# Input modulation for the high part moved into the Scalar engine's activation, with the Vector engine's modulation and low-part passes regrouped

A Trainium2 kernel in raw Bass, reviewed for correctness before it was run.

## The reference

~~~python
import math
import jax, jax.numpy as jnp
from jax import lax
import numpy as np
D_MODEL = 2048
BATCH = 1
SEQ = 128
DEPTH = 1
DEC_BATCH = 1
DEC_SEQ = 512
PAST_LEN = 128
GRID_W = 64
RET_HEADS = 8
RET_DK = 128
RET_DV = 128
D_RET = RET_HEADS * RET_DV
HG_HEADS = 8
HG_DK = 128
HG_DV = 128
D_HG = HG_HEADS * HG_DV
D_MIX = D_RET + D_HG
N_IN_PARTS = 9
D_IN = N_IN_PARTS * 1024
CHUNK = 64
ROPE_BASE = 10000.0
EPS = 1e-6
kernel_name = 'bidir_retention_hgrn2_hybrid_step'
F32 = jnp.float32
def rms_norm(x, w=None):
    xf = x.astype(F32)
    y = xf * lax.rsqrt(jnp.mean(xf * xf, axis=-1, keepdims=True) + EPS)
    if w is not None:
        y = y * w.astype(F32)
    return y.astype(x.dtype)
def axial_rope(x, row, col):
    half = x.shape[-1] // 2
    nf = half // 2
    freqs = ROPE_BASE ** (-jnp.arange(nf, dtype=F32) / nf)
    def rot(xp, pos):
        ang = pos[:, None] * freqs[None, :]
        cos, sin = jnp.cos(ang), jnp.sin(ang)
        x1, x2 = xp[..., :nf], xp[..., nf:]
        return jnp.concatenate([x1 * cos - x2 * sin, x1 * sin + x2 * cos], axis=-1)
    return jnp.concatenate([rot(x[..., :half], row), rot(x[..., half:], col)], axis=-1)
def to_chunks(t):
    b, h, l, d = t.shape
    return t.reshape(b, h, l // CHUNK, CHUNK, d).transpose(2, 0, 1, 3, 4)
def from_chunks(t):
    n, b, h, c, d = t.shape
    return t.transpose(1, 2, 0, 3, 4).reshape(b, h, n * c, d)
def retention_scan(q, k, v, log_gamma, s0):
    idx = jnp.arange(CHUNK, dtype=F32)
    rel = idx[:, None] - idx[None, :]
    lg = log_gamma.astype(F32)
    intra = jnp.where(rel >= 0, jnp.exp(lg[:, None, None] * jnp.maximum(rel, 0.0)), 0.0)
    q_dec = jnp.exp(lg[:, None] * (idx + 1.0))[:, :, None]
    k_dec = jnp.exp(lg[:, None] * (CHUNK - 1.0 - idx))[:, :, None]
    c_dec = jnp.exp(lg * CHUNK)[:, None, None]
    def step(s, qkv):
        qc, kc, vc = qkv
        scores = jnp.einsum('bhid,bhjd->bhij', qc, kc) * intra
        o = (jnp.einsum('bhij,bhjv->bhiv', scores, vc)
             + jnp.einsum('bhid,bhdv->bhiv', qc * q_dec, s))
        s = s * c_dec + jnp.einsum('bhjd,bhjv->bhdv', kc * k_dec, vc)
        return s, o
    s_fin, o = lax.scan(step, s0.astype(F32), (to_chunks(q), to_chunks(k), to_chunks(v)))
    return from_chunks(o), s_fin
def hgrn2_scan(q, k, v, log_f, s0):
    idx = jnp.arange(CHUNK)
    causal = (idx[:, None] >= idx[None, :])[None, None, :, :, None]
    def step(s, inp):
        qc, kc, vc, lfc = inp
        b = jnp.cumsum(lfc, axis=-2)
        diff = b[:, :, :, None, :] - b[:, :, None, :, :]
        decay = jnp.exp(jnp.where(causal, diff, -jnp.inf))
        scores = jnp.einsum('bhid,bhjd,bhijd->bhij', qc, kc, decay)
        o = (jnp.einsum('bhij,bhjv->bhiv', scores, vc)
             + jnp.einsum('bhid,bhdv->bhiv', qc * jnp.exp(b), s))
        b_last = b[:, :, -1:, :]
        s = (jnp.exp(b_last[:, :, 0, :])[..., None] * s
             + jnp.einsum('bhjd,bhjv->bhdv', kc * jnp.exp(b_last - b), vc))
        return s, o
    s_fin, o = lax.scan(step, s0.astype(F32),
                        (to_chunks(q), to_chunks(k), to_chunks(v), to_chunks(log_f)))
    return from_chunks(o), s_fin
def _flip(t):
    return jnp.flip(t, axis=2)
def hybrid_layer(x, mod, norm_w, w_in, w_out, ret_log_gamma, hg_lb, hg_norm_w, states, pos):
    bsz, seqlen, _ = x.shape
    shift, scale, gate = jnp.split(mod, 3, axis=-1)
    h = rms_norm(x, norm_w)
    h = h * (1.0 + scale[:, None, :]) + shift[:, None, :]
    proj = h @ w_in
    rq, rk, rv, rg, hq, hf_f, hf_b, hi, hg = jnp.split(proj, N_IN_PARTS, axis=-1)
    def heads(t, n):
        return t.astype(F32).reshape(bsz, seqlen, n, -1).transpose(0, 2, 1, 3)
    def merge(t):
        return t.transpose(0, 2, 1, 3).reshape(bsz, seqlen, -1)
    s_rf0, s_rb0, s_hf0, s_hb0 = states
    q_r = heads(rq, RET_HEADS)
    k_r = heads(rk, RET_HEADS) * (RET_DK ** -0.5)
    v_r = heads(rv, RET_HEADS)
    if pos is not None:
        q_r = axial_rope(q_r, pos[0], pos[1])
        k_r = axial_rope(k_r, pos[0], pos[1])
    o_rf, s_rf = retention_scan(q_r, k_r, v_r, ret_log_gamma[0], s_rf0)
    o_rb, s_rb = retention_scan(_flip(q_r), _flip(k_r), _flip(v_r), ret_log_gamma[1], s_rb0)
    o_r = merge(rms_norm(o_rf + _flip(o_rb))) * jax.nn.silu(rg)
    def forget(z, lb):
        f = lb[None, None, :] + (1.0 - lb[None, None, :]) * jax.nn.sigmoid(z.astype(F32))
        return heads(jnp.log(f), HG_HEADS), heads(1.0 - f, HG_HEADS)
    q_h = heads(hq, HG_HEADS)
    v_h = heads(hi, HG_HEADS)
    lf_f, k_f = forget(hf_f, hg_lb[0])
    lf_b, k_b = forget(hf_b, hg_lb[1])
    o_hf, s_hf = hgrn2_scan(q_h, k_f, v_h, lf_f, s_hf0)
    o_hb, s_hb = hgrn2_scan(_flip(q_h), _flip(k_b), _flip(v_h), _flip(lf_b), s_hb0)
    o_h = merge(rms_norm(o_hf + _flip(o_hb), hg_norm_w)) * jax.nn.silu(hg)
    out = jnp.concatenate([o_r, o_h], axis=-1).astype(x.dtype) @ w_out
    x = x + (gate[:, None, :] * out).astype(x.dtype)
    return x, (s_rf, s_rb, s_hf, s_hb)
def setup_inputs(seed: int = 0) -> dict:
    key = jax.random.key(seed)
    ks = jax.random.split(key, 20)
    nrm = jax.random.normal
    state_ret_shape = (DEC_BATCH, DEPTH, RET_HEADS, RET_DK, RET_DV)
    state_hg_shape = (DEC_BATCH, DEPTH, HG_HEADS, HG_DK, HG_DV)
    base_decay = jnp.log(2.0 ** (-5.0 - jnp.arange(RET_HEADS, dtype=F32)))
    return {
        'x_prompt': nrm(ks[0], (BATCH, SEQ, D_MODEL), F32),
        'x_sample': nrm(ks[1], (DEC_BATCH, DEC_SEQ, D_MODEL), F32),
        'state_ret_fwd': nrm(ks[2], state_ret_shape, F32),
        'state_ret_bwd': nrm(ks[3], state_ret_shape, F32),
        'state_hgrn_fwd': nrm(ks[4], state_hg_shape, F32),
        'state_hgrn_bwd': nrm(ks[5], state_hg_shape, F32),
        'c': nrm(ks[6], (DEC_BATCH, D_MODEL), F32),
        'c_ctx': nrm(ks[7], (D_MODEL,), F32),
        'norm_w': 1.0 + 0.02 * nrm(ks[8], (DEPTH, D_MODEL), F32),
        'w_ada': 0.5 * D_MODEL ** -0.5 * nrm(ks[9], (DEPTH, D_MODEL, 3 * D_MODEL), F32),
        'b_ada': 0.02 * nrm(ks[10], (DEPTH, 3 * D_MODEL), F32),
        'w_in': D_MODEL ** -0.5 * nrm(ks[11], (DEPTH, D_MODEL, D_IN), F32),
        'ret_decay': base_decay[None, None, :] + 0.1 * nrm(ks[12], (DEPTH, 2, RET_HEADS), F32),
        'hg_lower_bounds': 0.1 * nrm(ks[13], (2, DEPTH + 1, D_HG), F32),
        'hg_norm_w': 1.0 + 0.02 * nrm(ks[14], (DEPTH, HG_DV), F32),
        'w_out': D_MIX ** -0.5 * nrm(ks[15], (DEPTH, D_MIX, D_MODEL), F32),
        'final_norm_w': 1.0 + 0.02 * nrm(ks[16], (D_MODEL,), F32),
    }
def reference(x_prompt, x_sample, state_ret_fwd, state_ret_bwd, state_hgrn_fwd, state_hgrn_bwd,
              c, c_ctx, norm_w, w_ada, b_ada, w_in, ret_decay, hg_lower_bounds, hg_norm_w,
              w_out, final_norm_w):
    lb_all = jnp.cumsum(jax.nn.softmax(hg_lower_bounds.astype(F32), axis=1), axis=1)
    n_lat = x_sample.shape[1]
    rows = n_lat // GRID_W
    row = jnp.repeat(jnp.arange(rows, dtype=F32), GRID_W)
    col = jnp.tile(jnp.arange(GRID_W, dtype=F32), rows)
    xp = x_prompt
    bp = x_prompt.shape[0]
    zr = jnp.zeros((bp, RET_HEADS, RET_DK, RET_DV), F32)
    zh = jnp.zeros((bp, HG_HEADS, HG_DK, HG_DV), F32)
    st_rf, st_rb, st_hf, st_hb = [], [], [], []
    for l in range(DEPTH):
        log_gamma = jnp.log1p(-jnp.exp(ret_decay[l].astype(F32)))
        mod_ctx = jax.nn.silu(c_ctx)[None, :] @ w_ada[l] + b_ada[l]
        xp, (s_rf, s_rb, s_hf, s_hb) = hybrid_layer(
            xp, mod_ctx, norm_w[l], w_in[l], w_out[l], log_gamma, lb_all[:, l],
            hg_norm_w[l], (zr, zr, zh, zh), None)
        st_rf.append(s_rf); st_rb.append(s_rb); st_hf.append(s_hf); st_hb.append(s_hb)
    new_ret_fwd = jnp.stack(st_rf, axis=1).astype(x_prompt.dtype)
    new_ret_bwd = jnp.stack(st_rb, axis=1).astype(x_prompt.dtype)
    new_hgrn_fwd = jnp.stack(st_hf, axis=1).astype(x_prompt.dtype)
    new_hgrn_bwd = jnp.stack(st_hb, axis=1).astype(x_prompt.dtype)
    y_prompt = rms_norm(xp, final_norm_w)
    xs = x_sample
    for l in range(DEPTH):
        log_gamma = jnp.log1p(-jnp.exp(ret_decay[l].astype(F32)))
        mod_lat = jax.nn.silu(c) @ w_ada[l] + b_ada[l]
        xs, _ = hybrid_layer(
            xs, mod_lat, norm_w[l], w_in[l], w_out[l], log_gamma, lb_all[:, l], hg_norm_w[l],
            (state_ret_fwd[:, l], state_ret_bwd[:, l], state_hgrn_fwd[:, l], state_hgrn_bwd[:, l]),
            (row, col))
    y_sample = rms_norm(xs, final_norm_w)
    return (y_prompt, y_sample, new_ret_fwd, new_ret_bwd, new_hgrn_fwd, new_hgrn_bwd)
_drawn_inputs = setup_inputs
def setup_inputs(seed=0):
    import zlib
    import numpy as np
    out = dict(_drawn_inputs(seed))
    spreads = {}
    factors = {'state_hgrn_fwd': 5.947, 'state_hgrn_bwd': 6.983, 'hg_norm_w': 8.0, 'final_norm_w': 2.905}
    for name, (base, spread) in spreads.items():
        noise = np.random.default_rng([zlib.crc32(name.encode()), seed]).standard_normal(out[name].shape)
        drawn = base * np.exp(spread * noise) if base else spread * noise
        out[name] = __import__('jax').numpy.asarray(drawn.astype(out[name].dtype))
    for name, factor in factors.items():
        out[name] = (out[name] * factor).astype(out[name].dtype)
    return out
~~~

## The kernel before

This version passed the check below.

Parts that the change does not touch are left out, as marked.

~~~python
from contextlib import ExitStack
import concourse.bass as bass
from concourse import mybir
P = 128
D_MODEL = 2048
KT = D_MODEL // P
CTX, LAT = 128, 512
T = CTX + LAT
TILES = T // P
HALF = T // 2
HEADS = 8
PARTS = 9
HEAD_COLS = HEADS * P
COLUMN_PARTS = (0, 1, 5, 6, 4)
TOKEN_PARTS = (2, 3, 7, 8)
COLUMN_CHUNKS = 2 * len(COLUMN_PARTS)
GROUP_PARTS = (5, 6, 0, 1)
GROUP_BANKS = (2, 3, 0, 1)
QUERY_CHUNKS = 2
CHUNKS = 2 * PARTS
KC = KT // 2
CHUNK_COLS = KC * P
WIDE = 512
WK = CHUNK_COLS // WIDE
WCHUNKS = KT // WK
EARLY = 3
QUAD = P // 4
QUARTERS = 4
ADA_GROUPS = 2 * QUARTERS
ADA_COLS = D_MODEL // QUARTERS
ADA_K = KT // QUARTERS
ADA_ROWS = 4
GROUP_CHUNKS = KT // ADA_ROWS
ADA_CHUNKS = ADA_GROUPS * GROUP_CHUNKS
ADA_SLOTS = 4
ADA_TILE = ADA_COLS // 4
X_SPANS = ((0, 4), (4, 8), (8, 12), (12, 14), (14, 16))
X_LOADS = len(X_SPANS)
SQUARES = 4
GATE_BLOCKS, GATE_SLOTS = 4, 2
GATE_FROM = 2
GATE_PLACES = (2, 3, 5, 7, 9, 12, 14, 15)
GATE_LOADS = (3, 4, 6, 8, 9, 11, 13, 16)
GATE_CHUNKS = len(GATE_PLACES)
GATE_K = KT // GATE_CHUNKS
GATE_STEPS = 2 * KT
GATE_HALF = WIDE // 2
WARM = 12
PE_SQUARES = (1, 3, 5, 7, 9, 11, 15)
DVE_SQUARES = (0, 2, 4, 6, 8, 10, 12, 13, 14)
VECS = 6 * HEADS + P + 3 * KT
OUT_BLOCKS = D_MODEL // WIDE
FIRST_PASS, RESIDENT, TOGETHER = OUT_BLOCKS * WCHUNKS, 2, 4
OUT_CHUNKS = FIRST_PASS + WCHUNKS - RESIDENT
LEFT = (D_MODEL - WIDE) // 2
LEVELS = 7
PRODUCTS = LEVELS + 1
DK_SCALE = float(P) ** -0.5
EPS = 1e-6
GRID_W = 64
ROTARY = P // 4
ROPE_BASE = 10000.0
# ... lines 63 to 65 left out
ALU = mybir.AluOpType
ACT = mybir.ActivationFunctionType
AX_X = mybir.AxisListType.X
C_IDENT, C_POS = 0, P
C_ONES = P + 4
C_SEL = C_ONES + P
NSTART = C_SEL + QUAD
C_COS = NSTART
C_SIN = C_COS + LAT
C_REL = C_SIN + LAT
REL = P
C_MASK = C_REL + REL
C_RESET = C_MASK + LEVELS * P
NCONST = C_RESET + T
def layer(nc, x_prompt, x_sample, s_ret_f, s_ret_b, s_hg_f, s_hg_b, c, c_ctx,
# ... lines 81 to 83 left out
    with ctx:
        def sb(name, shape, dt=F32):
            return ctx.enter_context(nc.sbuf_tensor(name, shape, dt))
        class Signal:
            def __init__(self, name, each=1):
                self.sem, self.each = ctx.enter_context(nc.semaphore(name)), each
# ... lines 90 to 94 left out
        con = sb("con", [P, NCONST])
        hT_hi = sb("hT_hi", [P, KT, T], F32R)
        hT_lo = sb("hT_lo", [P, KT, T], F32R)
        w_hi = sb("w_hi", [P, 2, CHUNK_COLS], F32R)
        w_lo = sb("w_lo", [P, 2, CHUNK_COLS], F32R)
        SMALL = 470 + P + 4 * TILES + 3 * KT
        small = sb("small", [P, SMALL])
        AREA = 24832
# ... lines 103 to 107 left out
        ps = ctx.enter_context(nc.psum_tensor("ps", [P, 8, 512], F32))
        gate_dram = nc.dram_tensor("gate_scratch", (GATE_BLOCKS, 2 * 2, GATE_HALF), F32).ap()
        o_hi_dram = nc.dram_tensor("o_hi_scratch", (2 * HEADS, P, T), F32).ap()
        o_lo_dram = nc.dram_tensor("o_lo_scratch", (2 * HEADS, P, T), F32).ap()
# ... lines 112 to 147 left out
        KL = cols(2 * T).rearrange("p (s n) -> p s n", s=2)
        F = cols(2 * T).rearrange("p (s n) -> p s n", s=2)
        K = cols(2 * T).rearrange("p (s n) -> p s n", s=2)
        B = cols(2 * T).rearrange("p (s n) -> p s n", s=2)
        kl_tokens = cols(8 * P)
        kltok = kl_tokens.rearrange("p (t d) -> p t d", d=P)
        XE = cols(4 * T).rearrange("p (b s n) -> p b s n", b=2, s=2)
        S = cols(8 * P).rearrange("p (s t d) -> p s t d", s=2, t=4)
# ... lines 156 to 159 left out
        X0 = 3 * CHUNK_COLS
        x_in = area[:, X0:X0 + TILES * D_MODEL].rearrange("p (k n) -> p k n", k=KT)
        SLOT0 = X0 + TILES * D_MODEL + P
        ada_raw = area[:, SLOT0:SLOT0 + ADA_SLOTS * D_MODEL].rearrange("p (s n) -> p s n", s=ADA_SLOTS)
# ... lines 164 to 178 left out
        c_sig = sc(2 * KT).rearrange("p (w k) -> p w k", w=2)
        mods = sc(2 * KT).rearrange("p (w k) -> p w k", w=2)
        shifts = sc(2 * KT).rearrange("p (w k) -> p w k", w=2)
        packed = sc(VECS)
        lgr, lbT, hnw = packed[:, 0:2 * HEADS], packed[:, 2 * HEADS:6 * HEADS], packed[:, 6 * HEADS:6 * HEADS + P]
# ... lines 184 to 208 left out
        a_used = Signal("a_used")
        row_out, row_tr, mod_steps = Signal("row_out"), Signal("row_tr"), Signal("mod_steps")
        g_landed = [Signal(f"g_landed{j}", 16 * GATE_CHUNKS // GATE_SLOTS) for j in range(GATE_SLOTS)]
        g_step, g_sum, g_copied, g_io = Signal("g_step", GATE_STEPS), Signal("g_sum"), Signal("g_copied"), Signal("g_io", 2 * 16)
        h_norm, h_mod, h_hi, h_lo = Signal("h_norm"), Signal("h_mod"), Signal("h_hi"), Signal("h_lo")
        landed = [Signal(f"landed{j}", 16 * CHUNKS // 3) for j in range(3)]
        wt_hi, wt_lo, wt_used = Signal("wt_hi", CHUNKS), Signal("wt_lo", CHUNKS), Signal("wt_used", CHUNKS)
# ... lines 216 to 256 left out
        A, BB, C, DD = 4, 5, 6, 7
# ... lines 258 to 267 left out
            return ap.rearrange("p (s n) -> p s n", s=2)
        def tiles(ap):
            return ap.rearrange("p (t n) -> p t n", n=P)
        def blocks(ap, level):
            return ap.rearrange("p (b n) -> p b n", n=P >> level)
        def evac_order(nb):
            return [3, 4, 0, 1, 2] if nb == 1 else [0, 1, 2, 3, 4]
        def out_w(m, part_):
            if m < FIRST_PASS:
                return tiles((w_hi, w_lo)[part_][:, m % 2, :])
            at, t = (m - FIRST_PASS) // EARLY * KC, (m - FIRST_PASS) % EARLY
            return (hT_hi, hT_lo)[part_][:, at:at + KC, tile_cols(t)]
        def out_bank(nb, t):
            return ((0, 1, 2, 3, BB), (A, C, DD, 0, 1))[nb % 2][t]
        def ctx_scores(following, product):
            if following is None:
                return ps[:, BB if product <= 2 else DD, 0:P]
            return ps[:, DD, P:2 * P] if product < 4 else ps[:, DD, product % 2 * P:(product % 2 + 1) * P]
        def scores_bank(following, product):
            return C if following is not None and product in (5, 7) else A
        def query_chunk(h):
            return WCHUNKS if first_head(h) else 0
        def group_end(h):
            return WCHUNKS if first_head(h) else COLUMN_CHUNKS
        def grouped(h, n):
            return group_end(h) - WCHUNKS <= n < group_end(h)
        def query_banks(h):
            return C if first_head(h) else 0
        ctx_tokens = kl_tokens[:, 0:WIDE]
        def ctx_columns(following):
            return ps[:, DD, 0:P] if following is not None else ps[:, DD, P:2 * P]
        def token_bank(t):
            return BB if t == 0 else t - 1
        def mods_known(piece):
            return 2 * (piece + 1)
        def gate_block(h):
            return h - GATE_FROM
        def gate_done(c):
            return 2 * GATE_K * (c + 1)
        CLASSES = ((0, slice(0, P)), (1, slice(P, T)))
        LATENT_FIRST = (slice(LAT, T), slice(0, LAT))
        block = ctx.enter_context(nc.Block())
        @block.sync
        def _(sp):
            def load_ada(c):
                if c >= ADA_SLOTS:
                    sp.wait_ge(a_used.sem, a_used.at(c - ADA_SLOTS))
                sp.dma_start(ada_raw[:, c % ADA_SLOTS, :], w_mod[c]).then_inc(a_landed[c % ADA_SLOTS].sem, 16)
            def load_gate(h, c):
                b, slot = gate_block(h), c % GATE_SLOTS
                if c >= GATE_SLOTS:
                    sp.wait_ge(g_step.sem, g_step.at(b, gate_done(c - GATE_SLOTS)))
                else:
                    sp.wait_ge(wt_lo.sem, wt_lo.at(h, 1))
                if c == 0:
                    sp.dma_start(gate_sums[:, :, :], gate_bias[bass.ds(b, 1)].rearrange("b p n -> (b p) n").unsqueeze(1).broadcast_to([P, 2, WIDE])
                                 ).then_inc(g_io.sem, 16)
                sp.dma_start(gate_raw[:, slot, :], w_gate[bass.ds(b * GATE_CHUNKS + c, 1)].rearrange("c p n -> (c p) n")
                             ).then_inc(g_landed[slot].sem, 16)
            sp.dma_start(c_raw[:, 0, :], c_ctx.rearrange("(p k) -> p k", k=KT)).then_inc(c_in.sem, 16)
            sp.dma_start(c_raw[:, 1, :], c[0].rearrange("(p k) -> p k", k=KT)).then_inc(c_in.sem, 16)
            sp.dma_start(con[:, 0:NSTART], consts[:, 0:NSTART]).then_inc(con_start.sem, 16)
            for j in range(X_LOADS):
                ks = slice(*X_SPANS[j])
                sp.dma_start(x_in[:, ks, :], x_columns[:, ks, :]).then_inc(x_landed[j].sem, 16)
            def load(h, n):
                if n < 3:
# ... lines 335 to 411 left out
            def load_o(kt):
# ... lines 413 to 415 left out
                else:
                    sp.wait_ge(h_stored.sem, h_stored.at(last - 1))
                sp.dma_start(hT_hi[:, kt, :].bitcast(F32), o_hi_dram[kt]).then_inc(o_landed[kt // WK].sem, 16)
                sp.dma_start(hT_lo[:, kt, :].bitcast(F32), o_lo_dram[kt]).then_inc(o_landed[kt // WK].sem, 16)
            def load_w_out(m):
# ... lines 421 to 478 left out
            sp.wait_ge(y_right.sem, y_right.at(4))
            store_y(4, right)
            sp.wait_ge(y_left[1].sem, y_left[1].at(3))
            store_y(4, first)
            sp.wait_ge(y_left[0].sem, y_left[0].at(1))
            store_y(4, second)
            sp.wait_ge(y_stored.sem, y_stored.at(7))
            sp.wait_ge(r_state_stored.sem, r_state_stored.at(last))
            sp.wait_ge(h_state_stored.sem, h_state_stored.at(last))
        @block.scalar
        def _(act):
            act.preload_act_table_set("natural_log_exp_and_others")
            act.wait_ge(c_in.sem, c_in.at(1))
            act.activation(c_sig, c_raw, ACT.Exp, scale=-1.0).then_inc(c_exp.sem, 1)
            for k in range(KT):
                j = [span[1] > k for span in X_SPANS].index(True)
                act.wait_ge(x_landed[j].sem, x_landed[j].at(0))
                if k >= SQUARES:
                    if k - SQUARES in PE_SQUARES:
                        act.wait_ge(x_total.sem, x_total.at(PE_SQUARES.index(k - SQUARES)))
                    else:
                        act.wait_ge(x_sum.sem, x_sum.at(max(DVE_SQUARES.index(k - SQUARES) - 1, 0)))
                act.activation(x_squares[:, k % SQUARES, :], x_in[:, k, :], ACT.Square).then_inc(x_sq.sem, 1)
            def split(h, n):
                act.wait_ge(landed[n % 3].sem, landed[n % 3].at(h, 16 * (n // 3 + 1)))
                if n >= 2:
                    if due(wt_used, h, n - 1):
                        act.wait_ge(wt_used.sem, wt_used.at(h, n - 1))
                elif not (isinstance(h, int) and h == 0):
                    if due(wt_used, h - 1, CHUNKS + n - 1):
                        act.wait_ge(wt_used.sem, wt_used.at(h - 1, CHUNKS + n - 1))
                act.activation(w_hi[:, n % 2, :], raw[:, n % 3, :], ACT.Copy).then_inc(wt_hi.sem, 1)
            def high_input(k):
                act.wait_ge(h_mod.sem, h_mod.at(k))
                act.activation(hT_hi[:, k, :], x_in[:, k, :], ACT.Copy).then_inc(h_hi.sem, 1)
            def log_decays():
                act.wait_ge(vec_landed.sem, vec_landed.at(0))
                act.activation(lgt, lgr, ACT.Exp).then_inc(lg_act.sem, 1)
                act.wait_ge(lg_steps.sem, lg_steps.at(0, 1))
                act.activation(lg, lgu, ACT.Ln).then_inc(lg_act.sem, 1)
                act.wait_ge(lg_steps.sem, lg_steps.at(0, 9))
                act.activation(lbT, lbT, ACT.Exp).then_inc(lg_act.sem, 1)
                act.wait_ge(lg_steps.sem, lg_steps.at(0, 14))
                act.activation(gdec, lg, ACT.Exp, scale=float(P))
                act.activation(kdec, kdec, ACT.Exp).then_inc(lg_act.sem, 1)
            split(0, 0)
            act.wait_ge(x_total.sem, x_total.at(len(PE_SQUARES)))
            act.activation(rstd, x_total_ps, ACT.Ln, bias=eps_col, scale=1.0 / D_MODEL).then_inc(rstd_act.sem, 1)
            act.wait_ge(rstd_act.sem, rstd_act.at(0))
            act.activation(rstd, rstd, ACT.Exp, scale=-0.5).then_inc(rstd_act.sem, 1)
            for e in range(WCHUNKS):
                for k in range(WK * e, WK * (e + 1)):
                    high_input(k)
                if e < WCHUNKS - 1:
                    split(0, e + 1)
            def group_columns(h):
                for s in range(2):
                    act.wait_ge(pe_group.sem, pe_group.at(h, s + 1))
                    if due(pe_hkl, h - 1):
                        act.wait_ge(pe_hkl.sem, pe_hkl.at(h - 1))
                    act.activation(KL[:, s, P:T], ps[:, GROUP_BANKS[s], :], ACT.Exp, scale=-1.0).then_inc(h_ez.sem, 1)
                act.wait_ge(pe_group.sem, pe_group.at(h, 3))
                if due(r_qdec, h - 1):
                    act.wait_ge(r_qdec.sem, r_qdec.at(h - 1))
                act.activation(rq[:, P:T], ps[:, GROUP_BANKS[2], :], ACT.Copy).then_inc(r_q.sem, 1)
                act.wait_ge(pe_group.sem, pe_group.at(h, 4))
                if due(pe_ru, h - 1):
                    act.wait_ge(pe_ru.sem, pe_ru.at(h - 1))
                act.activation(rk[:, P:T], ps[:, GROUP_BANKS[3], :], ACT.Copy, scale=DK_SCALE).then_inc(r_k.sem, 1)
            def context_group(h):
                act.wait_ge(wt_used.sem, wt_used.at(h, group_end(h)))
                if due(pe_hu, h - 1):
                    act.wait_ge(pe_hu.sem, pe_hu.at(h - 1))
                act.activation(ctx_tokens[:, 0:3 * P], ps[:, BB, 0:3 * P], ACT.Copy)
                act.activation(ctx_tokens[:, 3 * P:4 * P], ps[:, BB, 3 * P:4 * P], ACT.Copy, scale=DK_SCALE).then_inc(ctx_copied.sem, 1)
            def context_columns(h):
                act.wait_ge(pe_group.sem, pe_group.at(h))
                for s in range(2):
                    act.activation(KL[:, s, 0:P], ps[:, A, tile_cols(s)], ACT.Exp, scale=-1.0)
                act.activation(rq[:, 0:P], ps[:, A, tile_cols(2)], ACT.Copy)
                act.activation(rk[:, 0:P], ps[:, A, tile_cols(3)], ACT.Copy).then_inc(ctx_copied.sem, 1)
            def queries(h):
                act.wait_ge(wt_used.sem, wt_used.at(h, query_chunk(h) + QUERY_CHUNKS))
                b = query_banks(h)
                act.activation(halves(hq_next[:, :]), ps[:, b:b + 2, 0:HALF], ACT.Copy).then_inc(h_q.sem, 1)
            def tokens_first(h):
                act.wait_ge(pe_tok.sem, pe_tok.at(h, 1))
                if due(h_gated, h - 1):
                    act.wait_ge(h_gated.sem, h_gated.at(h - 1))
                act.activation(tok[:, 1:3, :], ps[:, 0:2, :], ACT.Copy).then_inc(tok_act.sem, 1)
            def tokens_context(h):
                act.wait_ge(wt_used.sem, wt_used.at(h))
                act.activation(tok[:, 0, :], ps[:, BB, :], ACT.Copy).then_inc(tok_act.sem, 1)
            def retention_gate(h):
                act.wait_ge(tok_act.sem, tok_act.at(h))
                act.wait_ge(tok_dve.sem, tok_dve.at(h))
                if due(h_stored, h - 1):
                    act.wait_ge(h_stored.sem, h_stored.at(h - 1))
                act.activation(tiles(o_one), rgate, ACT.Exp, scale=-1.0).then_inc(r_eg.sem, 1)
            def hgrn_gate(h):
                act.activation(tiles(o_two), hgate, ACT.Exp, scale=-1.0).then_inc(h_eg.sem, 1)
            def retention_states(h):
                act.wait_ge(pe_ru.sem, pe_ru.at(h))
                if due(r_state_stored, h - 1):
                    act.wait_ge(r_state_stored.sem, r_state_stored.at(h - 1))
                act.activation(rst[:, 0, :], ps[:, C, 3 * P:4 * P], ACT.Copy)
                act.activation(rst[:, 1, :], ps[:, DD, 3 * P:4 * P], ACT.Copy).then_inc(r_state.sem, 1)
            def retention_norm(h, latent, context):
                act.wait_ge(pe_ro.sem, pe_ro.at(h))
# ... lines 588 to 591 left out
                act.wait_ge(r_sq.sem, r_sq.at(h))
                act.activation(rms_r, ssq_r, ACT.Ln, scale=1.0 / P, bias=eps_col).then_inc(r_rms.sem, 1)
                act.wait_ge(r_rms.sem, r_rms.at(h, 1))
                act.activation(rms_r, rms_r, ACT.Exp, scale=-0.5).then_inc(r_rms.sem, 1)
                act.wait_ge(r_rms.sem, r_rms.at(h, 2))
                for t in range(TILES):
                    o = ps[:, latent, tile_cols(t - 1)] if t else ps[:, context, 0:P]
                    i = act.activation(sT[:, tile_cols(t)], o, ACT.Copy, scale=rms_r[:, t:t + 1])
                    if t == 0:
                        i.then_inc(r_scaled.sem, 1)
                i.then_inc(r_scaled.sem, 1)
            def keys(h):
                act.wait_ge(pe_hkl.sem, pe_hkl.at(h))
                act.activation(kltok[:, 0:4, :], tiles(ps[:, C, :]), ACT.Copy)
                act.activation(kltok[:, 4:8, :], tiles(ps[:, DD, :]), ACT.Copy).then_inc(h_kltok.sem, 1)
            def context_states(h):
                act.wait_ge(pe_hu.sem, pe_hu.at(h))
                if due(h_state_stored, h - 1):
                    act.wait_ge(h_state_stored.sem, h_state_stored.at(h - 1))
                act.activation(hst[:, 0, :], ps[:, C, 0:P], ACT.Copy)
                act.activation(hst[:, 1, :], ps[:, DD, 0:P], ACT.Copy).then_inc(h_state.sem, 1)
            def decays(h, level):
                act.wait_ge(xq.sem, xq.at(h, level + 1))
# ... lines 615 to 617 left out
            def hgrn_norm(h):
# ... lines 619 to 623 left out
                act.wait_ge(h_sq.sem, h_sq.at(h))
                act.activation(rms_h, ssq_h, ACT.Ln, scale=1.0 / P, bias=eps_col).then_inc(h_rms.sem, 1)
                act.wait_ge(h_rms.sem, h_rms.at(h, 1))
                act.activation(rms_h, rms_h, ACT.Exp, scale=-0.5).then_inc(h_rms.sem, 1)
            def retention_high(h, out, context):
                act.wait_ge(pe_rt.sem, pe_rt.at(h))
                act.activation(out[:, P:T], ps[:, C, :], ACT.Copy)
                act.wait_ge(h_sT.sem, h_sT.at(h, 2))
                return act.activation(out[:, 0:P], context, ACT.Copy)
            def hgrn_high(h, out, context):
                act.wait_ge(pe_ht.sem, pe_ht.at(h))
                act.activation(out[:, P:T], ps[:, A, :], ACT.Copy)
                return act.activation(out[:, 0:P], context, ACT.Copy)
            def scan_factors(h):
                act.wait_ge(h_scan.sem, h_scan.at(h))
# ... lines 639 to 642 left out
            def gate_rows(h):
                b = gate_block(h)
                act.wait_ge(g_sum.sem, g_sum.at(b))
                act.wait_ge(g_io.sem, g_io.at(b, 16))
                act.activation(gate_out[:, :], ps[:, DD, 2 * P:4 * P], ACT.Copy).then_inc(g_copied.sem, 1)
                act.wait_ge(g_copied.sem, g_copied.at(b))
                act.dma_start(gate_dram[bass.ds(b, 1)].rearrange("b q n -> (b q) n"), gate_out[0:P:QUAD, :]).then_inc(g_io.sem, 16)
            def items(n, h, prev):
# ... lines 651 to 683 left out
                if n == 11:
                    act.wait_ge(h_q.sem, h_q.at(h))
                    if due(lq, h - 1):
                        act.wait_ge(lq.sem, lq.at(h - 1))
                        act.wait_ge(pe_level.sem, pe_level.at(h - 1))
                    act.activation(hq, hq_next[:, :], ACT.Copy).then_inc(h_query.sem, 1)
                if n == 13:
                    if prev is None:
# ... lines 692 to 696 left out
                    for s in range(2):
                        col = bass.ds(s * HEADS + h, 1)
                        act.activation(kcol[:, s:s + 1], kdec[:, col], ACT.Copy)
                        i = act.activation(qdec[:, s, :], rel, ACT.Exp, bias=dbias[:, col],
                                           scale=(lg if s == 0 else nlg)[:, col])
                    i.then_inc(r_dec.sem, 1)
                    act.wait_ge(h_gate.sem, h_gate.at(h, 10))
# ... lines 704 to 707 left out
                if n == 16:
                    act.wait_ge(r_dec.sem, r_dec.at(h))
                    act.wait_ge(pe_rkt.sem, pe_rkt.at(h))
                    for s in range(2):
                        act.activation(ktl[:, s, :, :], tiles(ps[:, A, s * P:(s + 3) * P]), ACT.Copy, scale=kcol[:, s:s + 1])
                    for s in range(2):
                        i = act.activation(kts[:, s, :], ctx_tokens[:, 3 * P:4 * P], ACT.Copy, scale=kcol[:, s:s + 1])
                    i.then_inc(r_kt.sem, 1)
                    scan_factors(h)
# ... lines 717 to 737 left out
            def split_w(m):
# ... lines 739 to 743 left out
                else:
                    act.wait_ge(wt_used.sem, wt_used.at(last, CHUNKS - 1 + m))
                act.activation(out_w(m, 0), tiles(raw[:, m % 3, :]), ACT.Copy).then_inc(d_hi.sem, 1)
            split_w(0)
            items(CHUNKS - 1, last, None)
# ... lines 749 to 762 left out
            decays(last, 4)
            retention_high(last, hT_hi[:, HEADS - 1, :], ctx_columns(None)).then_inc(o_hi.sem, 1)
            split_w(4)
            decays(last, 5)
# ... lines 767 to 770 left out
            split_w(7)
            hgrn_high(last, hT_hi[:, 2 * HEADS - 1, :], ctx_columns(None)).then_inc(o_hi.sem, 1)
            def square(m):
                nb, t = m // TILES, evac_order(m // TILES)[m % TILES]
# ... lines 775 to 777 left out
                act.activation(junk_out, x_res[:, t, nb * WIDE:(nb + 1) * WIDE], ACT.Square,
                               accum_out=ssq4[:, t, nb:nb + 1]).then_inc(d_sq.sem, 1)
            def last_norm(group, tokens):
                act.wait_ge(fin_steps.sem, fin_steps.at(group, 2))
                act.activation(rstd_o[:, tokens], var_o[:, tokens], ACT.Ln).then_inc(fin_act.sem, 1)
                act.wait_ge(fin_act.sem, fin_act.at(group, 1))
                act.activation(rstd_o[:, tokens], rstd_o[:, tokens], ACT.Exp, scale=-0.5).then_inc(fin_act.sem, 1)
            def finish_left(t):
                act.wait_ge(fin_steps.sem, fin_steps.at(0 if t < EARLY else t - EARLY + 1))
                act.wait_ge(weighted.sem, weighted.at(0))
                x = x_res[:, t, 0:LEFT if t == TILES - 1 else D_MODEL - WIDE]
                act.activation(x, x, ACT.Copy, scale=rstd_o[:, t:t + 1]).then_inc(y_left[1].sem, 1)
            for m in range(WCHUNKS, OUT_CHUNKS):
                nb, j = m // WCHUNKS, m % WCHUNKS
# ... lines 792 to 809 left out
        def _(dve):
# ... lines 811 to 877 left out
                if piece > 0:
                    dve.wait_ge(row_tr.sem, row_tr.at(piece - 1))
                v.tensor_copy(mod_row, ps[:, ada_bank(piece), 0:ADA_TILE]).then_inc(row_out.sem, 1)
            split(0, 0)
            dve.wait_ge(rstd_act.sem, rstd_act.at(0))
            rstd_step(v.tensor_scalar(var, x_total_ps, 1.0 / D_MODEL, EPS, ALU.mult, ALU.add))
            dve.wait_ge(rstd_act.sem, rstd_act.at(1))
            rstd_step(v.scalar_tensor_tensor(out=newt, in0=rstd, scalar=-0.5, in1=rstd, op0=ALU.mult, op1=ALU.mult))
            rstd_step(v.tensor_tensor(newt, newt, var, ALU.mult))
            modulation_row(0)
            rstd_step(v.scalar_tensor_tensor(out=rstd, in0=newt, scalar=1.5, in1=rstd, op0=ALU.add, op1=ALU.mult))
            def mod_step(i, count=[0]):
                count[0] += 1
                i.then_inc(mod_steps.sem, 1)
                dve.wait_ge(mod_steps.sem, mod_steps.at(0, count[0]))
            def modulation(piece):
                first = piece if piece < 2 else WK * (piece - 1)
                ks = slice(first, first + 1 if piece < 2 else first + WK)
                n = ks.stop - ks.start
                dve.wait_ge(row_tr.sem, row_tr.at(piece))
                columns = ps[:, ada_bank(piece), 0:2 * n * QUAD].rearrange("p (q m) -> p m q", m=QUAD)[:, 0:2, :]
                v.tensor_tensor(mods[:, :, ks], columns[:, :, 0:n], bias_cols[:, 1, ks].unsqueeze(1).broadcast_to([P, 2, n]), ALU.add)
                mod_step(v.tensor_tensor(shifts[:, :, ks], columns[:, :, n:2 * n],
                                         bias_cols[:, 0, ks].unsqueeze(1).broadcast_to([P, 2, n]), ALU.add))
                mod_step(v.scalar_tensor_tensor(out=mods[:, :, ks], in0=mods[:, :, ks], scalar=1.0,
                                                in1=nw[:, ks].unsqueeze(1).broadcast_to([P, 2, n]), op0=ALU.add, op1=ALU.mult))
            def normed_input(k):
                x = x_in[:, k, :]
                v.tensor_tensor(x[:, 0:P], x[:, 0:P], rstd[:, LATENT_FIRST[0]], ALU.mult)
                v.tensor_tensor(x[:, P:T], x[:, P:T], rstd[:, LATENT_FIRST[1]], ALU.mult).then_inc(h_norm.sem, 1)
            def modulated_input(k):
                dve.wait_ge(h_norm.sem, h_norm.at(k))
                for w, tokens in CLASSES:
                    x = x_in[:, k, tokens]
                    i = v.tensor_scalar(x, x, mods[:, w, k:k + 1], shifts[:, w, k:k + 1], ALU.mult, ALU.add)
                i.then_inc(h_mod.sem, 1)
            def low_input(k):
                dve.wait_ge(h_hi.sem, h_hi.at(k))
                v.tensor_tensor(hT_lo[:, k, :], x_in[:, k, :], hT_hi[:, k, :].bitcast(F32), ALU.subtract).then_inc(h_lo.sem, 1)
            dve.wait_ge(vec_landed.sem, vec_landed.at(0))
            normed_input(0)
            modulation(0)
            modulated_input(0)
            normed_input(1)
            low_input(0)
            modulation_row(1)
            modulation(1)
            modulated_input(1)
            low_input(1)
            for e in range(1, WCHUNKS):
                split(0, e)
                for k in range(WK * e, WK * (e + 1)):
                    normed_input(k)
                modulation_row(e + 1)
                modulation(e + 1)
                for k in range(WK * e, WK * (e + 1)):
                    modulated_input(k)
                for k in range(WK * e, WK * (e + 1)):
                    low_input(k)
            def reciprocal_half(buf, half, signal):
                part = buf[:, half * HALF:(half + 1) * HALF]
                return v.reciprocal(part, part).then_inc(signal.sem, 1)
            def group_reciprocals(h, s):
                buf = KL[:, s, P:T]
                dve.wait_ge(h_ez.sem, h_ez.at(h, s + 1))
                v.tensor_scalar(buf, buf, 1.0, None, ALU.add).then_inc(h_gate.sem, 1)
                dve.wait_ge(h_gate.sem, h_gate.at(h, 3 * s + 1))
                v.reciprocal(buf[:, 0:LAT // 2], buf[:, 0:LAT // 2]).then_inc(h_gate.sem, 1)
                v.reciprocal(buf[:, LAT // 2:LAT], buf[:, LAT // 2:LAT]).then_inc(h_gate.sem, 1)
            def context_reciprocals(h):
                buf = KL[:, :, 0:P]
                dve.wait_ge(ctx_copied.sem, ctx_copied.at(h))
                v.tensor_scalar(buf, buf, 1.0, None, ALU.add).then_inc(h_gate.sem, 1)
                dve.wait_ge(h_gate.sem, h_gate.at(h, 7))
                v.reciprocal(buf, buf).then_inc(h_gate.sem, 1)
            def own_decay(h, level):
                buf = XE[:, level % 2, 0, :]
                dve.wait_ge(xe.sem, xe.at(h, level + 1))
                v.tensor_tensor(buf, buf, hq, ALU.mult).then_inc(lq.sem, 1)
            def tokens_last(h):
                dve.wait_ge(pe_tok.sem, pe_tok.at(h, 2))
                if due(pe_ho, h - 1):
                    dve.wait_ge(pe_ho.sem, pe_ho.at(h - 1))
                v.tensor_copy(tok[:, 3:5, :], ps[:, 2:4, :]).then_inc(tok_dve.sem, 1)
            def retention_silu(h, step):
                if step == 0:
                    dve.wait_ge(r_eg.sem, r_eg.at(h))
                    v.tensor_scalar(o_one, o_one, 1.0, None, ALU.add).then_inc(r_silu.sem, 1)
                    dve.wait_ge(r_silu.sem, r_silu.at(h, 1))
                    reciprocal_half(o_one, 0, r_silu)
                else:
# ... lines 969 to 1227 left out
            dve.wait_ge(o_hi.sem, o_hi.at(0))
            retention_low(hT_hi[:, HEADS - 1, :], hT_lo[:, HEADS - 1, :], ctx_columns(None)).then_inc(o_lo.sem, 1)
            own_decay(last, 4)
            split_w(4)
# ... lines 1232 to 1246 left out
            dve.wait_ge(o_hi.sem, o_hi.at(1))
            hgrn_low(hT_hi[:, 2 * HEADS - 1, :], hT_lo[:, 2 * HEADS - 1, :], ctx_columns(None)).then_inc(o_lo.sem, 1)
            def gate_part(m):
                nb, t = m // TILES, evac_order(m // TILES)[m % TILES]
# ... lines 1251 to 1272 left out
            def fin_step(i, count=[0]):
                count[0] += 1
                i.then_inc(fin_steps.sem, 1)
                dve.wait_ge(fin_steps.sem, fin_steps.at(0, count[0]))
            def variance(tokens, squares):
                dve.wait_ge(d_sq.sem, d_sq.at(OUT_BLOCKS - 1, squares))
                fin_step(v.reduce_sum(ssq_out[:, tokens], ssq4[:, tokens, :], AX_X))
                fin_step(v.tensor_scalar(var_o[:, tokens], ssq_out[:, tokens], 1.0 / D_MODEL, EPS, ALU.mult, ALU.add))
            def last_norm(group, tokens):
                dve.wait_ge(fin_act.sem, fin_act.at(group))
                newton(rstd_o[:, tokens], var_o[:, tokens], newt_o[:, tokens], fin_step)
            def finish_left(t):
                dve.wait_ge(weighted.sem, weighted.at(0))
# ... lines 1286 to 1410 left out
        def _(pe):
            mm = nc.tensor.matmul
            pe.wait_ge(cs_ready.sem, cs_ready.at(0))
            def ada_chunk(c):
# ... lines 1415 to 1419 left out
                if piece >= 2 and first == 0:
                    pe.wait_ge(mod_steps.sem, mod_steps.at(0, mods_known(piece - 2)))
                for kk in range(rows):
                    k = first + kk
# ... lines 1424 to 1435 left out
            def group_part(n, kk, i, k):
                bank, w = GROUP_BANKS[i], slice(kk * WIDE + i * P, kk * WIDE + (i + 1) * P)
                mm(ps[:, bank, :], w_hi[:, n % 2, w], hT_hi[:, k, P:T], start=k == 0, stop=False)
                mm(ps[:, bank, :], w_hi[:, n % 2, w], hT_lo[:, k, P:T], start=False, stop=False)
                return mm(ps[:, bank, :], w_lo[:, n % 2, w], hT_hi[:, k, P:T], start=False, stop=k == KT - 1)
            def group_context(n, kk, k):
                w = slice(kk * WIDE, (kk + 1) * WIDE)
                mm(ps[:, BB, :], hT_hi[:, k, 0:P], w_hi[:, n % 2, w], start=k == 0, stop=False)
                mm(ps[:, BB, :], hT_hi[:, k, 0:P], w_lo[:, n % 2, w], start=False, stop=False)
                return mm(ps[:, BB, :], hT_lo[:, k, 0:P], w_hi[:, n % 2, w], start=False, stop=k == KT - 1)
# ... lines 1446 to 1516 left out
            def chunk(h, n):
                half = n % 2
                pe.wait_ge(wt_lo.sem, wt_lo.at(h, n + 1))
                if half == 0 and first_head(h):
                    pe.wait_ge(mod_steps.sem, mod_steps.at(0, mods_known(ADA_GROUPS)))
                elif half == 0:
                    pe.wait_ge(tok_act.sem, tok_act.at(h - 1, 1))
# ... lines 1524 to 1724 left out
            def out_tile(nb, m, kk, t, first=0, final=KT - 1):
# ... lines 1726 to 1729 left out
                return mm(out, hT_lo[:, k, tile_cols(t)], hi, start=False, stop=k == final)
            def first_block(j, kk, tokens=range(TILES)):
                kt = WK * j + kk
                pe.wait_ge(d_lo.sem, d_lo.at(0, j + 1))
# ... lines 1734 to 1843 left out
_INS = ["x_prompt", "x_sample", "state_ret_fwd", "state_ret_bwd", "state_hgrn_fwd", "state_hgrn_bwd", "c", "c_ctx",
        "w_out", "final_norm_w"]
_STATE = (1, 1, HEADS, P, P)
_OUTS = [(1, CTX, D_MODEL), (1, LAT, D_MODEL), _STATE, _STATE, _STATE, _STATE]
# ... lines 1848 to 1902 left out
def kernel(**inputs):
# ... lines 1904 to 1908 left out
    for name in _INS:
        a = np.ascontiguousarray(inputs[name])
        arrays[f"in_{name}"] = a
        args.append(nc.dram_tensor(f"in_{name}", a.shape, F32, kind="ExternalInput").ap())
    for name, a in _laid_out({name: np.asarray(a) for name, a in inputs.items()}).items():
        arrays[f"in_{name}"] = np.ascontiguousarray(a)
        args.append(nc.dram_tensor(f"in_{name}", a.shape, F32, kind="ExternalInput").ap())
    con = _constants()
    arrays["in_constants"] = con
    args.append(nc.dram_tensor("in_constants", con.shape, F32, kind="ExternalInput").ap())
    for i, shape in enumerate(_OUTS):
        args.append(nc.dram_tensor(f"out_{i}", shape, F32, kind="ExternalOutput").ap())
# ... lines 1921 to 1924 left out
~~~

## The change

The high part `hT_hi` used to wait until the Vector engine had modulated a slice of `x_in`. The Scalar engine now applies scale and shift itself, in an `ACT.Identity` activation with per-partition operands, as soon as the slice is normalised and its modulation columns are known. The Vector engine still forms the full fp32 modulated slice, from which it subtracts the high part to get `hT_lo`. In the loop from e = 1 on, each slice's modulation and subtraction now run back to back, so the two engines overlap and the matmuls can start earlier.

~~~diff
--- before.py
+++ after.py
@@ -297,8 +297,10 @@
         def ctx_columns(following):
             return ps[:, DD, 0:P] if following is not None else ps[:, DD, P:2 * P]
         def token_bank(t):
             return BB if t == 0 else t - 1
+        def slice_piece(k):
+            return k if k < WK else k // WK + 1
         def mods_known(piece):
             return 2 * (piece + 1)
         def gate_block(h):
             return h - GATE_FROM
@@ -508,10 +510,14 @@
                     if due(wt_used, h - 1, CHUNKS + n - 1):
                         act.wait_ge(wt_used.sem, wt_used.at(h - 1, CHUNKS + n - 1))
                 act.activation(w_hi[:, n % 2, :], raw[:, n % 3, :], ACT.Copy).then_inc(wt_hi.sem, 1)
             def high_input(k):
-                act.wait_ge(h_mod.sem, h_mod.at(k))
-                act.activation(hT_hi[:, k, :], x_in[:, k, :], ACT.Copy).then_inc(h_hi.sem, 1)
+                act.wait_ge(h_norm.sem, h_norm.at(k))
+                act.wait_ge(mod_steps.sem, mod_steps.at(0, mods_known(slice_piece(k))))
+                for w, tokens in CLASSES:
+                    i = act.activation(hT_hi[:, k, tokens], x_in[:, k, tokens], ACT.Identity,
+                                       bias=shifts[:, w, k:k + 1], scale=mods[:, w, k:k + 1])
+                i.then_inc(h_hi.sem, 1)
             def log_decays():
                 act.wait_ge(vec_landed.sem, vec_landed.at(0))
                 act.activation(lgt, lgr, ACT.Exp).then_inc(lg_act.sem, 1)
                 act.wait_ge(lg_steps.sem, lg_steps.at(0, 1))
@@ -907,13 +913,14 @@
                 v.tensor_tensor(x[:, P:T], x[:, P:T], rstd[:, LATENT_FIRST[1]], ALU.mult).then_inc(h_norm.sem, 1)
             def modulated_input(k):
                 dve.wait_ge(h_norm.sem, h_norm.at(k))
                 for w, tokens in CLASSES:
-                    x = x_in[:, k, tokens]
-                    i = v.tensor_scalar(x, x, mods[:, w, k:k + 1], shifts[:, w, k:k + 1], ALU.mult, ALU.add)
+                    i = v.tensor_scalar(x_in[:, k, tokens], x_in[:, k, tokens], mods[:, w, k:k + 1],
+                                        shifts[:, w, k:k + 1], ALU.mult, ALU.add)
                 i.then_inc(h_mod.sem, 1)
             def low_input(k):
                 dve.wait_ge(h_hi.sem, h_hi.at(k))
+                dve.wait_ge(h_mod.sem, h_mod.at(k))
                 v.tensor_tensor(hT_lo[:, k, :], x_in[:, k, :], hT_hi[:, k, :].bitcast(F32), ALU.subtract).then_inc(h_lo.sem, 1)
             dve.wait_ge(vec_landed.sem, vec_landed.at(0))
             normed_input(0)
             modulation(0)
@@ -931,9 +938,8 @@
                 modulation_row(e + 1)
                 modulation(e + 1)
                 for k in range(WK * e, WK * (e + 1)):
                     modulated_input(k)
-                for k in range(WK * e, WK * (e + 1)):
                     low_input(k)
             def reciprocal_half(buf, half, signal):
                 part = buf[:, half * HALF:(half + 1) * HALF]
                 return v.reciprocal(part, part).then_inc(signal.sem, 1)
~~~

## The check

The check is the build for the chip, then a run in the instruction-level simulator with its race detector on. The run must end, and the outputs must be finite and agree with the reference within bounds. The ways it can end:

A. it passes
B. a data race: two accesses to the same memory (SBUF, PSUM or DRAM) that nothing orders, a PSUM bank conflict among them
C. a semaphore race: a wait that different increments can meet, or an increment or clear that is not ordered with a wait and can change what the wait sees
D. deadlock or hang: instructions wait on each other for ever, whether the build finds the cycle, the simulator stops, or the run times out
E. NaN or inf turns up in an output or on the way
F. wrong values: finite, but they differ from the reference by more than the check allows
G. a read of memory that was never written or still holds another tile's data, or an access out of bounds
H. the build refuses the kernel: no space, an operand or instruction that the hardware rules do not allow, or a check of the builder such as low-precision accumulation
I. the chip stops the program with an error

## The review, before the run

**Least trusted place: `x_in[:, k, :]` between `high_input` and `modulated_input`.** In the old code the Vector engine normalised the slice, modulated it in place and raised `h_mod`. The Scalar engine waited on `h_mod` before reading, and `low_input` waited on `h_hi`. That made a single chain.

In the new code the Scalar engine reads the normalised slice after `act.wait_ge(h_norm.sem, h_norm.at(k))` and the `mod_steps` wait. The Vector engine still writes the same bytes: `v.tensor_scalar(x_in[:, k, tokens], x_in[:, k, tokens], ...)`. Its only wait in `modulated_input` is `h_norm.at(k)`, an increment from its own engine. The wait on `h_hi.at(k)` sits in `low_input`, after the write. Nothing therefore orders the Scalar read before the Vector overwrite.

Other edges that might order the two do not:
- For k = 0 the Vector order is `normed_input(0)`, `modulation(0)`, `modulated_input(0)`. The second `mod_step` brings `mod_steps` to 2, which releases both the Scalar read and the Vector write together.
- For e >= 1, `split(0, e)` on the Vector engine can wait only for Scalar work up to `wt_hi` of that chunk. The Scalar engine issues that before `high_input(2e)`.
- `modulation_row` and `modulation` wait on PE work, which does not depend on this `high_input`.
- For the odd slice of a pair, `low_input(k-1)` waits for `h_hi.at(k-1)`, which says nothing about `high_input(k)`.

So all 16 slices have an unordered read and write.

**Timing.** The overlap is real. By the Trainium skill's VectorE page, an SBUF instruction costs about 58 + FD/Accel cycles at 0.96 GHz. The 128-column context write then ends after roughly 130 to 190 ns, and the 512-column latent write begins. The same page gives ScalarE 224 + 128 cycles at 1.2 GHz for its context half, about 290 ns. Its latent read therefore meets columns already modulated and would modulate them a second time. `hT_lo = x - hT_hi` would absorb the difference in the sum. However, `lo` would no longer be small, and the matmuls omit the lo·lo product, so values would suffer as well. The race detector should report the conflict first.

**Checked and found safe**
- Piece index: WK = 2 and WCHUNKS = 8. `slice_piece` gives 0, 1, 2, 2, 3, 3 … 8, 8, matching `first = WK * (piece - 1)` in `modulation`.
- Counts: each piece makes two `mod_step` increments, so `mods_known(piece)` = 2(piece + 1) is exact, and 18 after piece 8. The Vector engine alone increments `mod_steps`, in order.
- `mods` and `shifts`: both are complete at `mods_known`, and later pieces write other columns.
- `h_hi`: one increment per slice, on the second activation of the class loop. `h_norm` and `h_mod` still get one each.
- `low_input`: the added `h_mod` wait orders the in-place write before the subtraction, and `h_hi` orders `hT_hi`.
- Deadlock: `h_hi(k)` needs only `h_norm(k)` and `mod_steps`, both issued earlier on the Vector engine. `split(0, e)` needs `high_input` through 2e−1, already fed by the previous trip. There is no cycle.
- Layout: `CLASSES` maps w = 0 to columns 0:P and w = 1 to P:T on both engines.
- Build: pointer scale and bias already appear in the `qdec` activation, and an F32R output was already written by `ACT.Copy`. The Trainium skill's ScalarE page lists identity as present in every table set, so no wrong table is used.
- Numerics if ordered: the Scalar affine rounds once and the Vector one may round twice, but the low part captures that difference.
- PSUM: no bank is newly touched.

A fix would have the Scalar read finish first (a wait on `h_hi` before the write), or have the modulated slice go to another buffer.

Chances: A 3%, B 91%, C 1%, D 1%, E 0.5%, F 2%, G 0.5%, H 1%, I 0%.

Forecast: B

## The result

The version failed with a data race.

~~~text
RaceCondition: Single-core race (core 0)
WRITE(area) without proper synchronization with prior op READ(area) which is Activation instruction #21, but this WRITE is only synchronized with Activation instructions through #20.
Prior Instruction I-977 : ACT Activation wait:S[mod_steps]>=2 out=[dt.float32r@hT_hi_set:[[10240, 128], [1, 128]]] in=[dt.float32@area_set+3072:[[24832, 128], [1, 128]], dt.float32@small_set+96:[[666, 128], [1, 1]], dt.float32@small_set+64:[[666, 128], [1, 1]], 0] func=ActivationFunctionType.Identity 
Current Instruction I-2337 : DVE TensorScalarPtr wait:S[h_norm]>=1 out=[dt.float32@area_set+3072:[[24832, 128], [1, 128]]] in=[dt.float32@area_set+3072:[[24832, 128], [1, 128]], dt.float32@small_set+64:[[666, 128], [1, 1]], dt.float32@small_set+96:[[666, 128], [1, 1]]] op0=AluOpType.mult reverse0=False op1=AluOpType.add reverse1=False apply_transpose=False is_tensor_scalar_addr=False is_scalar_tensor_tensor=False is_tensor_tensor_scan=False negate_second_output=False 
~~~

## The repair

A later version passed the same check. Against the failing version:

~~~diff
--- before.py
+++ after.py
@@ -292,18 +292,19 @@
         def grouped(h, n):
             return group_end(h) - WCHUNKS <= n < group_end(h)
         def query_banks(h):
             return C if first_head(h) else 0
         ctx_tokens = kl_tokens[:, 0:WIDE]
         def ctx_columns(following):
             return ps[:, DD, 0:P] if following is not None else ps[:, DD, P:2 * P]
         def token_bank(t):
             return BB if t == 0 else t - 1
+        modulated = (newt, var)
         def slice_piece(k):
             return k if k < WK else k // WK + 1
         def mods_known(piece):
             return 2 * (piece + 1)
         def gate_block(h):
             return h - GATE_FROM
         def gate_done(c):
             return 2 * GATE_K * (c + 1)
         CLASSES = ((0, slice(0, P)), (1, slice(P, T)))
@@ -908,25 +909,25 @@
                 mod_step(v.scalar_tensor_tensor(out=mods[:, :, ks], in0=mods[:, :, ks], scalar=1.0,
                                                 in1=nw[:, ks].unsqueeze(1).broadcast_to([P, 2, n]), op0=ALU.add, op1=ALU.mult))
             def normed_input(k):
                 x = x_in[:, k, :]
                 v.tensor_tensor(x[:, 0:P], x[:, 0:P], rstd[:, LATENT_FIRST[0]], ALU.mult)
                 v.tensor_tensor(x[:, P:T], x[:, P:T], rstd[:, LATENT_FIRST[1]], ALU.mult).then_inc(h_norm.sem, 1)
             def modulated_input(k):
                 dve.wait_ge(h_norm.sem, h_norm.at(k))
                 for w, tokens in CLASSES:
-                    i = v.tensor_scalar(x_in[:, k, tokens], x_in[:, k, tokens], mods[:, w, k:k + 1],
+                    i = v.tensor_scalar(modulated[k % 2][:, tokens], x_in[:, k, tokens], mods[:, w, k:k + 1],
                                         shifts[:, w, k:k + 1], ALU.mult, ALU.add)
                 i.then_inc(h_mod.sem, 1)
             def low_input(k):
                 dve.wait_ge(h_hi.sem, h_hi.at(k))
                 dve.wait_ge(h_mod.sem, h_mod.at(k))
-                v.tensor_tensor(hT_lo[:, k, :], x_in[:, k, :], hT_hi[:, k, :].bitcast(F32), ALU.subtract).then_inc(h_lo.sem, 1)
+                v.tensor_tensor(hT_lo[:, k, :], modulated[k % 2], hT_hi[:, k, :].bitcast(F32), ALU.subtract).then_inc(h_lo.sem, 1)
             dve.wait_ge(vec_landed.sem, vec_landed.at(0))
             normed_input(0)
             modulation(0)
             modulated_input(0)
             normed_input(1)
             low_input(0)
             modulation_row(1)
             modulation(1)
             modulated_input(1)
~~~

## Which parts matter

Each of these was run through the same check:

- only the part of the repair at lines 301 to 301 (from `def slice_piece(k):`) of the failing version: failed with a data race, as before
- the repair without its part at lines 917 to 917 (from `i = v.tensor_scalar(x_in[:, k, tokens], x_in[:, k, tokens], mods[:, w,`) of the failing version: failed with a data race, as before
- the repair without its part at lines 923 to 923 (from `v.tensor_tensor(hT_lo[:, k, :], x_in[:, k, :], hT_hi[:, k, :].bitcast(`) of the failing version: gave wrong values ("output 0 (1, 128, 2048): relative error 6.676e-01 (under 2e-2 is asked for); farthest at (0, 25, 1465): 8.248493194580078 for -16.173097610473633 / output 1 (1, 512, 2048): relative error 6.676e-01 (under 2e-2 is asked for); farthest at (0, 80, 1563): -20.872970581054688 for 7.804793834686279 / output 2 (1, 1, 8, 128, 128): relative error 7.618e-01 (under 2e-2 is asked for); farthest at (0, 0, 7, 9, 19): 0.17487095296382904 for 13.733404159545898")

## Why

**The fault.** `high_input` used to wait on `h_mod`, which the Vector engine raised after modulating the slice in place. The change replaces that with `act.wait_ge(h_norm.sem, h_norm.at(k))` and `act.wait_ge(mod_steps.sem, mod_steps.at(0, mods_known(slice_piece(k))))`. The Scalar engine therefore now reads the normalised slice `x_in[:, k, tokens]`. `modulated_input` still writes that same slice: `v.tensor_scalar(x_in[:, k, tokens], x_in[:, k, tokens], ...)`. Its only wait is `h_norm.at(k)`, which the Vector engine raises itself. The wait on `h_hi.at(k)` stands in `low_input`, after the write. Reader and writer are released by the same Vector progress, and nothing orders one before the other.

**How the message comes about.** `X0 = 3 * CHUNK_COLS` is 3 × 1024 = 3072, so `area_set+3072` with 128 columns is slice 0, context columns. The reader carries `wait:S[mod_steps]>=2`, which is `mods_known(0)`. The writer carries `wait:S[h_norm]>=1`.

Counting Scalar activations from one in code order gives:
- the `c_sig` exponential is 1;
- the sixteen squares are 2 to 17;
- `split(0, 0)` is 18;
- the `Ln` and `Exp` on `rstd` are 19 and 20;
- the first activation of `high_input(0)` is 21.

The Vector engine's last wait that covers Scalar work before `modulated_input(0)` is `dve.wait_ge(rstd_act.sem, rstd_act.at(1))`, which covers number 20. That is the tool's "through #20", and the read it misses is #21.

The tool message names one conflict. By the code the later slices have the same gap, but no run lists them.

**The repair.** `modulated = (newt, var)` names two scratch buffers that the root computation used earlier. `modulated_input` now writes `modulated[k % 2][:, tokens]`, so in the printed lines of this phase nothing overwrites `x_in[:, k, :]` after `normed_input(k)`. The Scalar read then has no such writer to race with. This cures the fault and does not merely silence the check. In the lines printed, only the Vector engine touches `newt` and `var`. `low_input` then subtracts from the new buffer.

The partial runs separate the roles:
- With only the definition at line 301, the race stays.
- Without the part at line 917, the race stays. The redirected write is what removes it.
- Without the part at line 923, the run reaches the output comparison and fails with relative error 6.676e-01. The race is gone, but `hT_lo` becomes the normalised slice minus the modulated high part, so high plus low gives back the unmodulated input.

The definition is needed because both other parts use the name. A repair without it was not run.

**Lines that have nothing to do with it.** `slice_piece`, the added `h_mod` wait in `low_input` and the merged modulate-and-subtract loop all remain in the passing version. The `ACT.Identity` activation also remains unchanged: it is the read side of the race, and the repair moves the write instead.

**Not settled.** No run shows whether one scratch buffer would do, or whether a wait on `h_hi` before the in-place write would pass. By the code, such a wait would hold the Vector engine's modulation of a slice until the Scalar engine had read that slice, and so give up that overlap.

## On a chip

By the code, the two engines touch the same SBUF bytes with no semaphore between them, and the Trainium skill's big-picture architecture page calls unsynchronised concurrent access a real hazard. If the write wins, `hT_hi` holds values modulated twice. `hT_lo` is the modulated slice minus whatever `hT_hi` holds, so their sum would largely absorb this and the likely harm is timing-dependent loss of precision; no run shows its size.

## The review in hindsight

The review was right, and it named the exact place. The deciding step was this one: "Its only wait in `modulated_input` is `h_norm.at(k)`, an increment from its own engine. The wait on `h_hi.at(k)` sits in `low_input`, after the write."

It then tested the other edges that might have ordered the pair: `split`, the modulation pieces, and the previous slice's `h_hi`. It also noted that for slice 0 the second `mod_step` releases both sides at once, which is the pair the tool printed.

It proposed another buffer for the modulated slice as a fix, and the passing version does that. Its other proposal, a wait on `h_hi` before the write, was not run. Its remark that values would suffer was not tested by any run of the unrepaired race, since the detector stopped the program first. It gave wrong values only 2%.

## What to carry to other kernels

When a consumer's wait is moved to an earlier producer step, look for every later in-place write to the same bytes. The old wait may have been what kept that write ahead of the read, and the new order needs a wait the other way or a second buffer, whose own reuse must be checked as well. A wait placed after the write, or one met by an increment from the writer's own engine, does not by itself hold the write back until another engine's read is done. When a result moves to a new buffer, move its readers too: the run without that part lost the race and gained wrong values.
